# A change to a kernel

A Trainium2 kernel in raw Bass. Each change is traced through the code before it is run; then its result is given, and at the end why.

## The inputs

From the reference program:

~~~python
D_MODEL = 1024
BATCH = 1
SEQ = 1024
DEPTH = 2
RET_HEADS = 4
RET_DK = 128
RET_DV = 256
RET_CHUNK = 128
RET_THETA = 10000.0
DIL_HEADS = 8
DIL_HD = 64
DIL_PAIRS = ((128, 1), (512, 4), (2048, 16))
DIL_BLOCK = 128
ROPE_THETA = 500000.0
ROPE_DIMS = DIL_HD // 4
GDN_HEADS = 8
GDN_DK = 128
GDN_DV = 128
GDN_CHUNK = 64
GDN_CONV = 4
D_FF = 2816
FFN_CONV = 3
DN_ALPHA = (2.0 * DEPTH) ** 0.25
DN_BETA = (8.0 * DEPTH) ** -0.25
EPS = 1e-5
N_EVEN = (DEPTH + 1) // 2
N_ODD = DEPTH // 2
RET_QK_W = RET_HEADS * RET_DK
RET_V_W = RET_HEADS * RET_DV
DIL_W = DIL_HEADS * DIL_HD
EV_IN = 2 * RET_QK_W + 2 * RET_V_W + 3 * DIL_W
EV_MIX = RET_V_W + DIL_W
GDN_W = GDN_HEADS * GDN_DK
OD_IN = 4 * GDN_W + 2 * GDN_HEADS
kernel_name = "hybrid_retention_dilated_gdn_deepnorm"
F32 = jnp.float32
_drawn_inputs = setup_inputs
def setup_inputs(seed: int = 0) -> dict:
    key = jax.random.key(seed)
    ks = jax.random.split(key, 20)
    nrm = lambda kk, shape, scale: jax.random.normal(kk, shape, F32) * scale
    x = nrm(ks[0], (BATCH, SEQ, D_MODEL), 1.0)
    start = jax.random.randint(ks[1], (BATCH, 1), 0, 4096, dtype=jnp.int32)
    positions = start + jnp.arange(SEQ, dtype=jnp.int32)[None, :]
    ev_w_in = nrm(ks[2], (N_EVEN, D_MODEL, EV_IN), D_MODEL ** -0.5)
    ev_w_out = nrm(ks[3], (N_EVEN, EV_MIX, D_MODEL), EV_MIX ** -0.5 * DN_BETA)
    od_w_in = nrm(ks[4], (N_ODD, D_MODEL, OD_IN), D_MODEL ** -0.5)
    od_conv_w = nrm(ks[5], (N_ODD, GDN_CONV, 3 * GDN_W), GDN_CONV ** -0.5)
    od_a_log = jnp.log(jax.random.uniform(ks[6], (N_ODD, GDN_HEADS), F32, 1.0, 16.0))
    dt = jnp.exp(jax.random.uniform(ks[7], (N_ODD, GDN_HEADS), F32, math.log(1e-3), math.log(1e-1)))
    od_dt_bias = dt + jnp.log(-jnp.expm1(-dt))
    od_norm_w = 1.0 + nrm(ks[8], (N_ODD, GDN_DV), 0.02)
    od_w_out = nrm(ks[9], (N_ODD, GDN_W, D_MODEL), GDN_W ** -0.5 * DN_BETA)
    ffn_w_up = nrm(ks[10], (DEPTH, D_MODEL, 2 * D_FF), D_MODEL ** -0.5)
    ffn_conv_w = nrm(ks[11], (DEPTH, FFN_CONV, 2 * D_FF), FFN_CONV ** -0.5)
    ffn_conv_b = nrm(ks[12], (DEPTH, 2 * D_FF), 0.01)
    ffn_w_down = nrm(ks[13], (DEPTH, D_FF, D_MODEL), D_FF ** -0.5 * DN_BETA)
    ln1_g = 1.0 + nrm(ks[14], (DEPTH, D_MODEL), 0.02)
    ln1_b = nrm(ks[15], (DEPTH, D_MODEL), 0.01)
    ln2_g = 1.0 + nrm(ks[16], (DEPTH, D_MODEL), 0.02)
    ln2_b = nrm(ks[17], (DEPTH, D_MODEL), 0.01)
    return {"x": x, "positions": positions, "ev_w_in": ev_w_in, "ev_w_out": ev_w_out,
            "od_w_in": od_w_in, "od_conv_w": od_conv_w, "od_a_log": od_a_log,
            "od_dt_bias": od_dt_bias, "od_norm_w": od_norm_w, "od_w_out": od_w_out,
            "ffn_w_up": ffn_w_up, "ffn_conv_w": ffn_conv_w, "ffn_conv_b": ffn_conv_b,
            "ffn_w_down": ffn_w_down, "ln1_g": ln1_g, "ln1_b": ln1_b,
            "ln2_g": ln2_g, "ln2_b": ln2_b}
def setup_inputs(seed=0):
    import zlib
    import numpy as np
    out = dict(_drawn_inputs(seed))
    spreads = {}
    factors = {'od_norm_w': 24.525, 'ffn_conv_b': 8.0, 'ln1_b': 3.571, 'ln2_b': 3.768}
    for name, (base, spread) in spreads.items():
        noise = np.random.default_rng([zlib.crc32(name.encode()), seed]).standard_normal(out[name].shape)
        drawn = base * np.exp(spread * noise) if base else spread * noise
        out[name] = __import__('jax').numpy.asarray(drawn.astype(out[name].dtype))
    for name, factor in factors.items():
        out[name] = (out[name] * factor).astype(out[name].dtype)
    return out
~~~

## The kernel

This version passes the check below. Parts that the changes do not touch are left out, as marked.

~~~python
from contextlib import ExitStack
import numpy as np
import concourse.bass as bass
import concourse.mybir as mybir
from concourse.alu_op_type import AluOpType as ALU
P = 128
SEQ = 1024
D = 1024
TT = SEQ // P
KD = D // P
NB = 512
HALF_T = TT // 2
# ... lines 13 to 57 left out
def project_tokens(nc, name, xhi, xlo, w, n_tiles, out, x_dram=None, beside=None, func=ACT.Copy):
    with ExitStack() as ctx:
# ... lines 60 to 147 left out
        def _(dve):
            def split_x(h, k):
                dve.wait_ge(x_hi_ready, h * KD + k + 1)
                dve.tensor_tensor(xlo[:, k, half(h)], x_raw[:, k, half(h)], f32(xhi[:, k, half(h)]),
                                  ALU.subtract).then_inc(x_lo_ready, 1)
            def split_lo(n, with_x=False):
                for k in range(KD):
                    dve.wait_ge(hi_ready, KD * n + k + 1)
                    dve.tensor_tensor(w_lo[:, k], w_raw[:, k], f32(w_hi[:, k]), ALU.subtract).then_inc(lo_ready, 1)
# ... lines 157 to 203 left out
def ffn_up(nc, name, xhi, xlo, w, taps_dram, h):
    with ExitStack() as ctx:
# ... lines 206 to 272 left out
        def _(dve):
# ... lines 274 to 276 left out
            def split_lo(j, s):
                dve.wait_ge(hi_ready, j + 1)
                dve.tensor_tensor(w_lo[:, s], w_raw[:], f32(w_hi[:, s]), ALU.subtract).then_inc(lo_ready, 1)
# ... lines 280 to 303 left out
def project_out(nc, name, a, k_tiles, w, resid, gain, bias, ident, out, hi=None, lo=None):
    with ExitStack() as ctx:
# ... lines 306 to 357 left out
        def _(sp):
# ... lines 359 to 367 left out
            sp.dma_start(gain_b[:], gain.broadcast_to([P, D])).then_inc(affine_in, 16)
            sp.dma_start(bias_b[:], bias.broadcast_to([P, D])).then_inc(affine_in, 16)
# ... lines 370 to 437 left out
        def _(dve):
            dve.sem_inc(lo_ready, 4)
            dve.memset(power[:], -0.5).then_inc(power_set, 1)
            def split_lo(hf, k, s):
                step = hf * k_tiles + k
                dve.wait_ge(hi_ready, 2 * step + 1)
                dve.tensor_tensor(a_lo[:, s], a[:, ds(k, 1), hf * HALF:(hf + 1) * HALF].rearrange("p a t -> p (a t)"),
                                  f32(a_hi[:, s]), ALU.subtract).then_inc(lo_ready, 1)
                dve.wait_ge(hi_ready, 2 * step + 2)
                dve.tensor_tensor(w_lo[:, s], w_raw[:, s], f32(w_hi[:, s]), ALU.subtract).then_inc(lo_ready, 1)
# ... lines 448 to 461 left out
            def centre(t):
                dve.wait_ge(moments, t + 1)
                dve.scalar_tensor_tensor(out=y[:, t], in0=y[:, t], scalar=mean_var[:, t, 0:1], in1=gain_b[:],
                                         op0=ALU.subtract, op1=ALU.mult).then_inc(centred, 1)
# ... lines 466 to 470 left out
            def turned_lo(t):
                if hi is not None:
                    tok = slice(t * P, (t + 1) * P)
                    dve.wait_ge(hi_copied, t + 1)
                    dve.tensor_tensor(lo[:, :, tok], turned_ps(t), f32(hi[:, :, tok]), ALU.subtract).then_inc(lo_copied, 1)
# ... lines 476 to 540 left out
def rotary_tables(sc, positions, inv_freq, cos, sin):
# ... lines 542 to 550 left out
    def loads(sp):
        sp.dma_start(pos_i[:], positions).then_inc(loaded, 16)
        sp.dma_start(inv[:], inv_freq.broadcast_to([P, ROT])).then_inc(loaded, 16)
    def reduce_angles(dve):
# ... lines 555 to 561 left out
        then_wait(dve.tensor_tensor(ang[:], pos[:].unsqueeze(2).broadcast_to([P, TT, ROT]),
                                    inv[:].unsqueeze(1).broadcast_to([P, TT, ROT]), ALU.mult))
# ... lines 564 to 594 left out
    return mask.astype(np.float32), np.concatenate([xi, zeta], 1).astype(np.float32), [float(x) for x in np.exp(P * lg)]
# ... lines 596 to 609 left out
def retention(nc, hp, mask_dram, factor_dram, chunk_decay, ident, cos, sin, a, dil_q, dil_k):
# ... lines 611 to 613 left out
    with ExitStack() as ctx:
# ... lines 615 to 634 left out
        bank = sc.psum("bank", [P, 8, NB])
        t_ps = bank[:, 0:3].rearrange("p b n -> p (b n)").rearrange("p (h t) -> p h t", t=P)
# ... lines 637 to 687 left out
        def _(dve):
# ... lines 689 to 695 left out
            def cosines(n, s):
                heads = qk[:, s].rearrange("p (h d) -> p h d", d=RET_DK)
                c = cos[:, ds(n, 1), 0:ROT_A].broadcast_to([P, 2 * H, ROT_A])
# ... lines 699 to 702 left out
            def rotate(n, s):
# ... lines 704 to 707 left out
                dve.tensor_tensor(rot[:, s, :, 0:ROT_A], prod[:, 0], prod[:, 2], ALU.subtract).then_inc(rot_done, 1)
# ... lines 709 to 735 left out
        def _(pool):
# ... lines 737 to 740 left out
            def rotate(n, s):
                heads = qk[:, s].rearrange("p (h d) -> p h d", d=RET_DK)
                sn = sin[:, ds(n, 1), 0:ROT_A].broadcast_to([P, 2 * H, ROT_A])
# ... lines 744 to 749 left out
                cb = cos[:, ds(n, 1), ROT_A:ROT].broadcast_to([P, NBH, ROT_B])
                sb = sin[:, ds(n, 1), ROT_A:ROT].broadcast_to([P, NBH, ROT_B])
# ... lines 752 to 755 left out
                pool.tensor_tensor(d1, prod_b[:, 0], prod_b[:, 2], ALU.subtract).then_inc(qk_rot, 1)
# ... lines 757 to 759 left out
                pool.tensor_tensor(scaled[:], rot[:, s], factor[:].unsqueeze(2).broadcast_to([P, 2 * H, RET_DK]),
# ... lines 761 to 775 left out
        def _(pe):
# ... lines 777 to 780 left out
            def output(n):
                pe.wait_ge(y_done, 8 + 4 * n + 4)
                for c in range(2 * H):
                    mm = pe.transpose(t_ps[:, c], y[:, c // 2, (c % 2) * P:(c % 2 + 1) * P], ident[:])
                mm.then_inc(y_turned, 1)
            def body(n, s, prev, one, two):
# ... lines 787 to 789 left out
                for h in range(2 * H):
                    pe.transpose(t_ps[:, h], rot[:, s, h], ident[:])
                pe.wait_ge(scaled_done, 2 + n + 1)
                for h in range(H):
                    mm = pe.transpose(t_ps[:, 2 * H + h], scaled[:, h], ident[:])
# ... lines 795 to 808 left out
                for c in range(NBH // 4):
                    mm = pe.transpose(t_ps[:, 2 * H + c], small[:, s, c * P:(c + 1) * P], ident[:])
# ... lines 811 to 826 left out
        def _(act):
# ... lines 828 to 830 left out
            def output(n):
                act.wait_ge(y_turned, 1 + n + 1)
                act.copy(a[:, 0:2 * H, ds(n * P, P)], t_ps[:, 0:2 * H]).then_inc(y_copied, 1)
            def body(n, s, prev, one, two):
# ... lines 835 to 839 left out
                act.copy(feat[:], t_ps).then_inc(feat_ready, 1)
                act.wait_ge(dq_turned, n + 1)
                act.mul(dil_q[:, :, ds(n * P, P)], t_ps[:, 2 * H:3 * H], DIL_HD ** -0.5).then_inc(dq_copied, 1)
# ... lines 843 to 882 left out
def dilated(nc, hp, masks, ident, parts, q_t, k_t, a):
# ... lines 884 to 888 left out
    with ExitStack() as ctx:
# ... lines 890 to 905 left out
        bank = sc.psum("bank", [P, 8, NB])
# ... lines 907 to 995 left out
        def _(pe):
# ... lines 997 to 1010 left out
            def turn_probs(u, high):
                for h in range(H // 2):
                    for b in range(0 if has_before(u) else 1, 2):
                        mm = pe.transpose(pt_ps[:, 2 * h + b], probs[:, u % 2, high * (H // 2) + h, b * P:(b + 1) * P],
                                          ident[:])
                mm.then_inc(pt_high if high else pt_low, 1)
# ... lines 1017 to 1050 left out
        def _(act):
            def exps(u, high):
                for h in range(H // 2 * high, H // 2 * (high + 1)):
# ... lines 1054 to 1057 left out
            def copy_probs(u, high):
                act.wait_ge(pt_high if high else pt_low, u + 1)
                half = slice(H, 2 * H) if high else slice(0, H)
                act.copy(own(probs_t[:, half], has_before(u)), own(pt_ps, has_before(u))
                         ).then_inc(high_copied if high else low_copied, 1)
# ... lines 1063 to 1068 left out
            for u in range(UNITS):
                for high in range(2):
                    copy_probs(u, high)
                    if u + 1 < UNITS:
                        exps(u + 1, high)
# ... lines 1074 to 1080 left out
        def _(dve):
# ... lines 1082 to 1099 left out
            def differences(t):
# ... lines 1101 to 1114 left out
                dve.tensor_tensor(weight[:, t % 2], peaks, top[:, t % 2].unsqueeze(1).broadcast_to([P, 3, H]), ALU.subtract
# ... lines 1116 to 1154 left out
        def _(pool):
# ... lines 1156 to 1160 left out
            for t in range(TT):
                pool.wait_ge(weighed, t + 1)
                pool.tensor_tensor(gathered[:, :, t], gathered[:, :, t],
                                   weight[:, t % 2].unsqueeze(3).broadcast_to([P, 3, H, DIL_OUT]), ALU.mult).then_inc(scaled, 1)
                pool.wait_ge(inverted, t + 1)
                pool.tensor_tensor(y[:, t], total[:, t % 2, :, 0:DIL_HD], inverse[:, t % 2].broadcast_to([P, H, DIL_HD]),
                                   ALU.mult).then_inc(y_done, 1)
def conv_tokens(nc, name, xhi, xlo, w, taps_dram, ident, n_tiles, feat, out, sumsq):
    QK, Q = 2 * GDN_HEADS, GDN_HEADS
    with ExitStack() as ctx:
# ... lines 1171 to 1276 left out
        def _(dve):
            def split_lo(j):
                dve.wait_ge(hi_ready, j + 1)
                dve.tensor_tensor(w_lo[:, j % 2], w_raw[:, j % 2], f32(w_hi[:, j % 2]), ALU.subtract).then_inc(lo_ready, 1)
# ... lines 1281 to 1295 left out
def project_decay(sc, lent, xhi, xlo, w_dram, a_log, dt_bias, upper, ident, gates, sumsq, gc_rows):
# ... lines 1297 to 1324 left out
    def loads(sp):
        sp.dma_start(w_raw[:], w_dram).then_inc(loaded, 16)
        sp.dma_start(rate[:], a_log.broadcast_to([P, H])).then_inc(loaded, 16)
        sp.dma_start(dt[:], dt_bias.broadcast_to([P, H])).then_inc(loaded, 16)
# ... lines 1329 to 1361 left out
        act.activation(exp_all[:], exp_all[:], ACT.Exp).then_inc(a_step, 1)
        act.wait_ge(d_step, 25)
        act.dma_start(c_next[0:P - 1], c[1:P]).then_inc(shifted, 16)
        act.wait_ge(gc_stored, 16)
    def lengths(pool):
        pool.memset(half[:], 0.5).then_inc(len_step, 1)
        pool.tensor_scalar(k_len[:], k_sumsq, 1e-6, None, ALU.add).then_inc(len_step, 1)
        pool.wait_ge(len_step, 2)
        pool.tensor_tensor(k_len[:], k_len[:], half[:], ALU.pow).then_inc(len_step, 1)
        pool.tensor_scalar(q_eps[:], q_sumsq, GDN_DK * EPS, GDN_DK * 1e-6 * EPS, ALU.mult, ALU.add).then_inc(len_step, 1)
        pool.wait_ge(shifted, 16)
        pool.tensor_tensor(cc[:], c[:], c_next[:], ALU.mult).then_inc(len_step, 1)
    def split_lo(dve):
        dve.wait_ge(split, 1)
        dve.tensor_tensor(w_lo[:], w_raw[:], f32(w_hi[:]), ALU.subtract).then_inc(split, 1)
    def gate_steps(dve):
        count = [0]
        def step(op):
            count[0] += 1
            op.then_inc(d_step, 1)
            dve.wait_ge(d_step, count[0])
        step(dve.memset(ones[:], 1.0))
        step(dve.memset(c_next[:], 0.0))
        dve.wait_ge(rows_done, 1)
        for hf in range(2):
            dve.tensor_copy(rows[:, hf * HALF:(hf + 1) * HALF], lent[hf][0:2 * H]).then_inc(rows_copied, 1)
        dve.wait_ge(projected, 1)
        step(dve.tensor_tensor(t[4][:], acc[:, :, H:2 * H], dt[:].unsqueeze(1).broadcast_to([P, TT, H]), ALU.add))
        step(dve.tensor_scalar(t[1][:], t[4][:], -1.0, None, ALU.mult))
        step(dve.tensor_tensor(t[1][:], t[1][:], t[4][:], ALU.min))
        step(dve.tensor_copy(t[0][:], acc[:, :, 0:H]))
        dve.wait_ge(a_step, 2)
        step(dve.tensor_scalar(t[2][:], t[1][:], 1.0, None, ALU.add))
        step(dve.tensor_scalar(t[5][:], t[2][:], -1.0, None, ALU.add))
        step(dve.tensor_scalar(t[6][:], t[5][:], 0.0, None, ALU.is_equal))
        step(dve.tensor_tensor(t[5][:], t[5][:], t[6][:], ALU.add))
        step(dve.reciprocal(t[5][:], t[5][:]))
        dve.wait_ge(a_step, 4)
        step(dve.tensor_tensor(t[3][:], t[3][:], t[5][:], ALU.mult))
        step(dve.tensor_tensor(t[3][:], t[3][:], t[6][:], ALU.add))
        step(dve.tensor_tensor(t[3][:], t[3][:], t[1][:], ALU.mult))
        step(dve.tensor_scalar(t[4][:], t[4][:], 0.0, None, ALU.max))
        step(dve.tensor_tensor(t[4][:], t[4][:], t[3][:], ALU.add))
        step(dve.tensor_tensor(t[4][:], t[4][:], rate[:].unsqueeze(1).broadcast_to([P, TT, H]), ALU.mult))
        step(dve.tensor_scalar(g[:], t[4][:], -1.0, None, ALU.mult))
        step(dve.tensor_scalar(t[7][:], t[0][:], 1.0, None, ALU.add))
        dve.reciprocal(beta[:], t[7][:]).then_inc(split, 1)
        dve.wait_ge(summed, 1)
        step(dve.tensor_copy(gc[:].rearrange("p t h -> p (t h)"), sums))
        dve.tensor_copy(exp_all[:].rearrange("p t h -> p (t h)"), whole).then_inc(split, 1)
        step(dve.tensor_tensor(exp_rest[:].rearrange("p t h -> p (t h)"), whole,
                               gc[:].rearrange("p t h -> p (t h)"), ALU.subtract))
        step(dve.tensor_copy(turned_gc[:], turned_sums))
        step(dve.tensor_scalar(c[:], k_sumsq, 1e-6, None, ALU.add))
        step(dve.reciprocal(c[:], c[:]))
        dve.wait_ge(split, 4)
        step(dve.tensor_tensor(c[:], c[:], beta[:], ALU.mult))
    return Beside(loads=loads, act_early=split_hi, dve_early=split_lo, pe_early=project, pe_between=turn,
                  dve_late=gate_steps, act_late=exponentials, pe_halfway=sum_chunks, pool=lengths)
LEVELS = 6
BLK = P // 2
def delta_constants():
    i = np.arange(P)
    upper = (i[None, :] >= i[:, None]).astype(np.float32)
    r, j = i[:, None] % BLK, np.arange(BLK)[None, :]
    first = -((r // 2 == j // 2) & (r < j)).astype(np.float32)
    unit = (r == j).astype(np.float32)
    joins = []
    for level in range(1, LEVELS):
        b = 2 ** level
        joins.append((r // (2 * b) == j // (2 * b)) & (r % (2 * b) >= b) & (j % (2 * b) < b))
    return upper, np.stack([first, unit]), np.stack(joins).astype(np.float32)
# ... lines 1434 to 1441 stand in the diff
        x = sc.sbuf("x", [P, 2, 2 * H, P])
        x_t = sc.sbuf("x_t", [P, 2, 2 * H, P])
        gate = sc.sbuf("gate", [P, 2, H, P])
        gc_row = sc.sbuf("gc_row", [P, 2, H, P])
        exp_row = sc.sbuf("exp_row", [P, H, P])
        decay = sc.sbuf("decay", [P, H, P])
        b_mat = sc.sbuf("b_mat", [P, 2, H, P])
        attn = sc.sbuf("attn", [P, 2, H, P])
        k_d = sc.sbuf("k_d", [P, 2, H, P])
        v_s = sc.sbuf("v_s", [P, H, P])
        k_et = sc.sbuf("k_et", [P, H, P])
        q_et = sc.sbuf("q_et", [P, 2, H, P])
        first_c = sc.sbuf("first_c", [P, H, BLK])
        unit_c = sc.sbuf("unit_c", [P, H, BLK])
        xt = sc.sbuf("xt", [P, H, P])
        xt_blk = sc.sbuf("xt_blk", [P, 2, H, BLK])
        x_blk = sc.sbuf("x_blk", [P, H, BLK])
        t_m = sc.sbuf("t_m", [P, H, BLK])
        u = sc.sbuf("u", [P, H, P])
        v_new = sc.sbuf("v_new", [P, H, P])
        state = sc.sbuf("state", [P, 2, H, P])
        state_d = sc.sbuf("state_d", [P, H, P])
        y = sc.sbuf("y", [P, H, P])
        squares = sc.sbuf("squares", [P, H, P])
        gated = sc.sbuf("gated", [P, H, P])
        weight = sc.sbuf("weight", [P, P])
        hidden = sc.sbuf("hidden", [P, P])
        first = sc.sbuf("first", [P, 2, BLK])
        joins = sc.sbuf("joins", [P, LEVELS - 1, BLK])
        neg_gc = sc.sbuf("neg_gc", [P, TT, H])
        power = sc.sbuf("power", [P, H])
        o_sumsq = sc.sbuf("o_sumsq", [P, H])
        o_norm = sc.sbuf("o_norm", [P, H])
        bank = sc.psum("bank", [P, 8, NB])
# ... lines 1476 to 1481 stand in the diff
        consts_in = sc.sem("consts_in")
        consts_set = sc.sem("consts_set")
        x_in = [sc.sem(f"x_in{s}") for s in range(2)]
        x_t_in = [sc.sem(f"x_t_in{s}") for s in range(2)]
        gc_in = [sc.sem(f"gc_in{s}") for s in range(2)]
        gate_in = [sc.sem(f"gate_in{s}") for s in range(2)]
        decay_cut, decay_exp, exp_row_done = sc.sem("decay_cut"), sc.sem("decay_exp"), sc.sem("exp_row_done")
        kk_done, b_done = sc.sem("kk_done"), sc.sem("b_done")
        qk_done, attn_done = sc.sem("qk_done"), sc.sem("attn_done")
        diag_done, first_done, start_done = sc.sem("diag_done"), sc.sem("first_done"), sc.sem("start_done")
        x_done, x_copied = sc.sem("x_done"), sc.sem("x_copied")
        tiles_seen = sc.sem("tiles_seen")
        t_done, tm_done = sc.sem("t_done"), sc.sem("tm_done")
        d_done, xt_done, x_joined = sc.sem("d_done"), sc.sem("xt_done"), sc.sem("x_joined")
        xt_zeroed, xt_placed = sc.sem("xt_zeroed"), sc.sem("xt_placed")
        k_d_done, v_s_done = sc.sem("k_d_done"), sc.sem("v_s_done")
        k_et_done, q_et_done = sc.sem("k_et_done"), sc.sem("q_et_done")
        ks_done, u_done = sc.sem("ks_done"), sc.sem("u_done")
        v_done, v_copied = sc.sem("v_done"), sc.sem("v_copied")
        kv_done, state_done, state_d_done = sc.sem("kv_done"), sc.sem("state_done"), sc.sem("state_d_done")
        o_done, y_copied = sc.sem("o_done"), sc.sem("y_copied")
        o_squared, o_summed, o_norm_step = sc.sem("o_squared"), sc.sem("o_summed"), sc.sem("o_norm_step")
        weighted, gated_done, y_done = sc.sem("weighted"), sc.sem("gated_done"), sc.sem("y_done")
        y_turned, out_copied = sc.sem("y_turned"), sc.sem("out_copied")
        block = ctx.enter_context(nc.Block())
        def per_head(ap, width=P):
# ... lines 1508 to 1513 stand in the diff
            return range(q * HG, (q + 1) * HG)
        @block.sync
        def _(sp):
            def load_chunk(m):
                s = m % 2
                if m > 1:
                    sp.wait_ge(decay_cut, m - 1)
                    sp.wait_ge(exp_row_done, m - 1)
                sp.dma_start(gc_row[:, s].rearrange("p h t -> p (h t)"),
                             gc_rows[m * H:(m + 1) * H].rearrange("(a h) t -> a (h t)", a=1).broadcast_to([P, H * P])
                             ).then_inc(gc_in[s], 16)
                if m > 1:
                    sp.wait_ge(kk_done, 2 * (m - 1))
                    sp.wait_ge(qk_done, 2 * (m - 1))
                    sp.wait_ge(k_et_done, m - 1)
                    sp.wait_ge(q_et_done, m - 1)
                sp.dma_start(x_t[:, s], feat[:, :, m * P:(m + 1) * P].rearrange("h d t -> d h t")).then_inc(x_t_in[s], 16)
                if m > 1:
                    sp.wait_ge(k_d_done, H * (m - 1))
                    sp.wait_ge(v_s_done, H * (m - 1))
                sp.dma_start(x[:, s].rearrange("p h d -> p (h d)"), kv[m]).then_inc(x_in[s], 16)
            def load_gate(m):
                if m > 1:
                    sp.wait_ge(gated_done, m - 1)
                sp.dma_start(gate[:, m % 2].rearrange("p h d -> p (h d)"), gate_dram[m * P:(m + 1) * P, :]
                             ).then_inc(gate_in[m % 2], 16)
            load_chunk(0)
            sp.dma_start(first[:], first_dram.rearrange("l p n -> p l n")).then_inc(consts_in, 16)
            sp.dma_start(joins[:], joins_dram.rearrange("l p n -> p l n")).then_inc(consts_in, 16)
            sp.dma_start(weight[:], norm_w.broadcast_to([P, P])).then_inc(consts_in, 16)
            load_chunk(1)
            for m in range(2, TT):
                load_gate(m - 2)
                load_chunk(m)
            load_gate(TT - 2)
            load_gate(TT - 1)
        @block.tensor
        def _(pe):
            def kk(m, q):
                pe.wait_ge(x_t_in[m % 2], 16 * (m // 2) + 16)
                if m > 0:
                    pe.wait_ge(u_done, 2 * (m - 1) + q + 1)
                for h in in_group(q):
                    mm = pe.matmul(c_ps[q][:, h % HG], x_t[:, m % 2, H + h], x_t[:, m % 2, H + h], start=True, stop=True)
                mm.then_inc(kk_done, 1)
            def qk(m, q):
                if m == 1:
                    pe.wait_ge(attn_done, q + 1)
                if m > 1:
                    pe.wait_ge(y_copied, 2 * (m - 2) + q + 1)
                for h in in_group(q):
                    mm = pe.matmul(d4_ps[q][:, h % HG], x_t[:, m % 2, H + h], x_t[:, m % 2, h], start=True, stop=True)
                mm.then_inc(qk_done, 1)
            def first_x(m):
                pe.wait_ge(start_done, m + 1)
                if m > 0:
                    pe.wait_ge(x_joined, JV * m)
                pe.sem_inc(tiles_seen, 1)
                for q in range(2):
                    for h in in_group(q):
                        for half in (low, high):
                            mm = pe.matmul(first_ps[q][half, h % HG], xt_blk[half, m % 2, h], ident[half, half], start=True, stop=True)
                    mm.then_inc(x_done, 1)
            def products_b(n, l, q):
                if l == 1:
                    pe.wait_ge(x_copied, 2 * n + q + 1)
                    pe.wait_ge(b_done, 2 * n + q + 1)
# ... lines 1581 to 1587 stand in the diff
                    if l == LEVELS:
                        mm = pe.matmul(t_ps[q][high, h % HG], b[low, h, high], x_blk[low, h], start=True, stop=True)
# ... lines 1590 to 1605 stand in the diff
                for h in in_group(q):
                    if l == LEVELS:
                        mm = pe.matmul(d_ps[q][low, h % HG], t_m[high, h], xt_blk[high, s, h], start=True, stop=True)
                    else:
                        for half in (low, high):
# ... lines 1611 to 1617 stand in the diff
                if n > 1:
                    pe.wait_ge(out_copied, n - 1)
                else:
                    pe.wait_ge(b_done, 2 * n + q + 1)
                for h in in_group(q):
                    mm = pe.matmul(c_ps[q][:, h % HG], k_et[:, h], state[:, n % 2, h], start=True, stop=True)
                mm.then_inc(ks_done, 1)
            def outputs(n, q):
                s = n % 2
                pe.wait_ge(q_et_done, n + 1)
                pe.wait_ge(attn_done, 2 * n + q + 1)
                pe.wait_ge(v_copied, 2 * n + q + 1)
                if n + 1 < TT:
                    pe.wait_ge(state_done, 2 + 2 * n + q + 1)
                else:
                    pe.wait_ge(y_copied, 2 * (n - 1) + q + 1)
                for h in in_group(q):
                    pe.matmul(d4_ps[q][:, h % HG], q_et[:, s, h], state[:, s, h], start=True, stop=False)
                    mm = pe.matmul(d4_ps[q][:, h % HG], attn[:, s, h], v_new[:, h], start=False, stop=True)
                mm.then_inc(o_done, 1)
            def new_values(n, q):
# ... lines 1639 to 1645 stand in the diff
            def turn_out(n):
                pe.wait_ge(y_done, H * (n + 1))
                if n + 2 < TT:
                    pe.wait_ge(b_done, 2 * (n + 2) + 2)
                elif n + 2 == TT:
                    pe.wait_ge(u_done, 2 * TT)
                else:
                    pe.wait_ge(out_copied, TT - 1)
                for h in range(H):
                    mm = pe.transpose(c_both[:, h], gated[:, h], ident[:])
                mm.then_inc(y_turned, 1)
            def key_values(n, q):
                pe.wait_ge(k_d_done, H * (n + 1))
                pe.wait_ge(v_copied, 2 * n + q + 1)
                pe.wait_ge(attn_done, 2 * (n + 1) + q + 1)
                for h in in_group(q):
                    mm = pe.matmul(d4_ps[q][:, h % HG], k_d[:, n % 2, h], v_new[:, h], start=True, stop=True)
                mm.then_inc(kv_done, 1)
            for q in range(2):
                kk(0, q)
            for q in range(2):
                qk(0, q)
            first_x(0)
            for q in range(2):
                products_b(0, 1, q)
            for n in range(TT):
                more = n + 1 < TT
                if n > 0:
                    for q in range(2):
                        key_values(n - 1, q)
                for l in range(1, LEVELS + 1):
                    if l > 1:
                        for q in range(2):
                            products_b(n, l, q)
                    if l == 2:
                        k_state(n, 1)
                    if l == 3 and n > 0:
                        outputs(n - 1, 1)
                    if l == 4 and more:
                        kk(n + 1, 1)
                    if l == 5 and more:
                        qk(n + 1, 1)
                    if l == LEVELS and more:
                        first_x(n + 1)
                    for q in range(2):
                        products_x(n, l, q)
                    if l == 1:
                        k_state(n, 0)
                    if l == 2 and n > 0:
                        outputs(n - 1, 0)
                    if l == 3 and more:
                        kk(n + 1, 0)
                    if l == 4 and more:
                        qk(n + 1, 0)
                    if l == LEVELS and n > 0:
                        turn_out(n - 1)
                for q in range(2):
                    new_values(n, q)
                if more:
                    for q in range(2):
                        products_b(n + 1, 1, q)
            for q in range(2):
                outputs(TT - 1, q)
            turn_out(TT - 1)
        @block.scalar
        def _(act):
            def decays(m):
                s = m % 2
                act.wait_ge(gc_in[s], 16 * (m // 2) + 16)
                act.wait_ge(decay_cut, m + 1)
                for h in range(H):
                    act.activation(decay[:, h], decay[:, h], ACT.Exp, bias=neg_gc[:, m, h:h + 1]).then_inc(decay_exp, 1)
                if m > 0:
                    act.wait_ge(k_et_done, m)
                    act.wait_ge(q_et_done, m)
                act.activation(exp_row[:], gc_row[:, s], ACT.Exp).then_inc(exp_row_done, 1)
            def copy_y(n):
                for q in range(2):
                    act.wait_ge(o_done, 2 * n + q + 1)
                    if q == 0 and n > 0:
                        act.wait_ge(gated_done, n)
                        act.wait_ge(o_squared, n)
                    act.copy(group(y, q), d4_ps[q]).then_inc(y_copied, 1)
                act.wait_ge(y_copied, 2 * n + 2)
                if n > 0:
                    act.wait_ge(o_summed, n)
                act.activation(squares[:], y[:], ACT.Square, scale=GDN_DV ** -0.5).then_inc(o_squared, 1)
            def fade_state(n):
                act.wait_ge(state_done, 2 + 2 * n)
                for h in range(H):
                    act.activation(state_d[:, h], state[:, n % 2, h], ACT.Copy, scale=exp_all[:, n, h:h + 1]).then_inc(state_d_done, 1)
            def scale_values(m):
                act.wait_ge(x_in[m % 2], 16 * (m // 2) + 16)
                if m > 0:
                    act.wait_ge(u_done, 2 * m)
                for h in range(H):
                    act.activation(v_s[:, h], x[:, m % 2, H + h], ACT.Copy, scale=k_len[:, m, h:h + 1]).then_inc(v_s_done, 1)
            def scale_rows(m):
                if m > 1:
                    act.wait_ge(kv_done, 2 * (m - 1))
                for h in range(H):
                    act.activation(k_d[:, m % 2, h], x[:, m % 2, h], ACT.Copy, scale=exp_rest[:, m, h:h + 1]).then_inc(k_d_done, 1)
            def finish_outputs(n):
                act.wait_ge(gated_done, n + 1)
                act.wait_ge(o_norm_step, 2 * n + 2)
# ... lines 1751 to 1757 stand in the diff
                    act.copy(xt[half, :, half], xt_blk[half, n % 2]).then_inc(xt_placed, 1)
            def copy_v(n):
                if n > 0:
                    act.wait_ge(kv_done, 2 * n)
                    act.wait_ge(o_done, 2 * n)
                for q in range(2):
                    act.wait_ge(v_done, 2 * n + q + 1)
                    act.copy(group(v_new, q), v_ps[q]).then_inc(v_copied, 1)
            def copy_x(m):
                if m > 0:
                    act.wait_ge(t_done, LV * m)
                for q in range(2):
                    act.wait_ge(x_done, 2 * m + q + 1)
                    act.copy(group(x_blk, q), first_ps[q]).then_inc(x_copied, 1)
            def copy_out(n):
                act.wait_ge(y_turned, n + 1)
                act.copy(a[:, 0:H, n * P:(n + 1) * P], c_both).then_inc(out_copied, 1)
            act.wait_ge(consts_set, 1)
            decays(0)
            scale_values(0)
            copy_x(0)
            scale_rows(0)
            for n in range(TT):
                more = n + 1 < TT
                if more:
                    decays(n + 1)
                    fade_state(n)
                if n > 0:
                    copy_y(n - 1)
                if more:
                    scale_values(n + 1)
                    scale_rows(n + 1)
                if n > 0:
                    finish_outputs(n - 1)
                place_blocks(n)
                if more:
                    copy_x(n + 1)
                copy_v(n)
                if n > 0:
                    copy_out(n - 1)
            copy_y(TT - 1)
            finish_outputs(TT - 1)
            copy_out(TT - 1)
        @block.vector
        def _(dve):
            dve.tensor_scalar(neg_gc[:], gc[:], -1.0, None, ALU.mult).then_inc(consts_set, 1)
            dve.memset(power[:], -0.5).then_inc(consts_set, 1)
            dve.tensor_scalar(hidden[:], upper[:], HIDDEN, -HIDDEN, ALU.mult, ALU.add).then_inc(consts_set, 1)
            dve.memset(xt[high, :, low], 0.0).then_inc(xt_zeroed, 1)
            for q in range(2):
                dve.memset(group(state[:, 0], q), 0.0).then_inc(state_done, 1)
            dve.wait_ge(consts_in, 48)
            def decayed_keys(m, q):
                dve.wait_ge(kk_done, 2 * m + q + 1)
                dve.wait_ge(decay_exp, H * (m + 1))
                if m > 1:
                    dve.wait_ge(t_done, LV * (m - 1))
                dve.tensor_tensor(group(b_mat[:, m % 2], q), c_ps[q], group(decay, q), ALU.mult).then_inc(b_done, 1)
            def decayed_queries(m, q):
                dve.wait_ge(qk_done, 2 * m + q + 1)
# ... lines 1818 to 1840 stand in the diff
                if n > 0:
                    dve.wait_ge(v_done, 2 * n)
                dve.tensor_tensor(group(u, q), group(v_s, q), c_ps[q], ALU.subtract).then_inc(u_done, 1)
            def next_state(n, q):
                dve.wait_ge(kv_done, 2 * n + q + 1)
                dve.wait_ge(state_d_done, H * (n + 1))
                if n > 0:
                    dve.wait_ge(o_done, 2 * n)
                dve.tensor_tensor(group(state[:, 1 - n % 2], q), group(state_d, q), d4_ps[q], ALU.add).then_inc(state_done, 1)
            def sum_outputs(n):
                dve.wait_ge(o_squared, n + 1)
                if n > 0:
                    dve.wait_ge(o_norm_step, 2 * n)
                dve.tensor_reduce(o_sumsq[:], squares[:], AX.X, ALU.add).then_inc(o_summed, 1)
            for q in range(2):
                decayed_keys(0, q)
            for q in range(2):
                decayed_queries(0, q)
# ... lines 1859 to 1866 stand in the diff
                    if l == 2:
                        rests(n, 1)
                    if l == 4 and more:
                        decayed_keys(n + 1, 0)
                    if l == 5 and more:
# ... lines 1872 to 1879 stand in the diff
                        sum_outputs(n - 1)
                    if l == 4 and more:
                        decayed_keys(n + 1, 1)
            sum_outputs(TT - 1)
        @block.gpsimd
        def _(pool):
            def cut_decay(m):
                pool.wait_ge(gc_in[m % 2], 16 * (m // 2) + 16)
                if m > 0:
                    pool.wait_ge(b_done, 2 * m)
                    pool.wait_ge(attn_done, 2 * m)
                pool.tensor_tensor(decay[:], gc_row[:, m % 2], heads(hidden[:]), ALU.add).then_inc(decay_cut, 1)
            def diagonals(m):
                if m > 0:
                    pool.wait_ge(start_done, m)
                pool.tensor_tensor(first_c[:], heads(first[:, 0]), per_head(cc[:, m], BLK), ALU.mult).then_inc(diag_done, 1)
                pool.tensor_tensor(unit_c[:], heads(first[:, 1]), per_head(c[:, m], BLK), ALU.mult).then_inc(diag_done, 1)
            def scale_keys(m):
                pool.wait_ge(exp_row_done, m + 1)
                pool.wait_ge(x_t_in[m % 2], 16 * (m // 2) + 16)
                if m > 0:
                    pool.wait_ge(ks_done, 2 * m)
                pool.tensor_tensor(k_et[:], x_t[:, m % 2, H:2 * H], exp_row[:], ALU.mult).then_inc(k_et_done, 1)
            def scale_queries(m):
                if m > 1:
                    pool.wait_ge(o_done, 2 * (m - 1))
                pool.tensor_tensor(q_et[:, m % 2], x_t[:, m % 2, 0:H], exp_row[:], ALU.mult).then_inc(q_et_done, 1)
            def start(m):
                s = m % 2
                pool.wait_ge(b_done, 2 * m + 2)
                pool.wait_ge(diag_done, 2 * m + 2)
                if m > 1:
                    pool.wait_ge(xt_placed, 2 * (m - 1))
                pool.wait_ge(k_et_done, m + 1)
                pool.wait_ge(q_et_done, m + 1)
                for i, half in enumerate((low, high)):
                    pool.tensor_tensor(xt_blk[half, s], b_mat[half, s, :, half], first_c[half], ALU.mult).then_inc(first_done, 1)
                    pool.wait_ge(first_done, 2 * m + i + 1)
                pool.tensor_tensor(xt_blk[:, s], xt_blk[:, s], unit_c[:], ALU.add).then_inc(start_done, 1)
            def weigh_gate(n):
                pool.wait_ge(gate_in[n % 2], 16 * (n // 2) + 16)
                pool.tensor_tensor(gate[:, n % 2], gate[:, n % 2], heads(weight[:]), ALU.mult).then_inc(weighted, 1)
            def gate_outputs(n):
                pool.wait_ge(weighted, n + 1)
                pool.wait_ge(y_copied, 2 * n + 2)
                if n > 0:
                    pool.wait_ge(y_turned, n)
                pool.tensor_tensor(gated[:], y[:], gate[:, n % 2], ALU.mult).then_inc(gated_done, 1)
            def output_norm(n):
                pool.wait_ge(o_summed, n + 1)
                if n > 0:
                    pool.wait_ge(y_done, H * n)
                pool.tensor_tensor(o_norm[:], o_sumsq[:], q_eps[:, n], ALU.add).then_inc(o_norm_step, 1)
                pool.wait_ge(o_norm_step, 2 * n + 1)
                pool.tensor_tensor(o_norm[:], o_norm[:], power[:], ALU.pow).then_inc(o_norm_step, 1)
            pool.wait_ge(consts_set, 3)
            pool.wait_ge(consts_in, 48)
            cut_decay(0)
            diagonals(0)
            scale_keys(0)
            scale_queries(0)
            start(0)
            for n in range(TT):
                more = n + 1 < TT
                if more:
                    cut_decay(n + 1)
                    diagonals(n + 1)
                    scale_keys(n + 1)
                if n > 0:
                    weigh_gate(n - 1)
                    gate_outputs(n - 1)
                if more:
# ... lines 1952 to 2091 left out
~~~

## The check

Each version is built for the chip and then run in the instruction-level simulator with its race detector on. The run must end, and the outputs must be finite and agree with the reference within bounds. A version can fail by a data race, a semaphore race, a deadlock, NaN or inf, wrong values, a read of memory that it has not written, or a refusal by the build. The simulator fills memory that was never written with NaN and refuses most reads of bytes that still belong to an earlier tile. The race detector takes semaphore waits and drains, with what follows from them, as order. Queue order serves between TensorE's matmuls and transposes, except in the row-tile case below; on another engine it does not order a compute instruction's write after an earlier compute instruction's read, whatever the distance. It also counts as data races, when nothing orders them, two engines on one PSUM bank and 32-partition quadrant, reads included; two matmuls from different row tiles of one tiling mode into one bank and quadrant; and two Pool instructions in which different Q7 cores both read or both write the same 16 partitions, the cores being counted from each operand's start partition. A wait on an engine's compute instruction covers its earlier compute instructions. Most reads of SBUF or PSUM bytes last written under another tensor's name are refused, padding included.

## Change 1, to the kernel above

~~~diff
--- before.py
+++ after.py
@@ -1434,8 +1434,8 @@
 def delta_rule(nc, feat, kv, gc_rows, gate_dram, norm_w, first_dram, joins_dram, upper, ident, gates, a):
     H = GDN_HEADS
     HG = H // 2
-    LV = 2 * LEVELS
-    JV = 2 * (LEVELS - 1)
+    LV = LEVELS
+    JV = LEVELS - 1
     beta, g, gc, exp_rest, exp_all, c, cc, k_len, q_eps = gates
     with ExitStack() as ctx:
         sc = Scope(nc, ctx, "gdn")
@@ -1476,6 +1476,7 @@
         fours = [bank[:, i].rearrange("p (h t) -> p h t", t=P) for i in range(8)]
         halves = bank[:].rearrange("p b (e h t) -> p b e h t", h=HG, t=BLK)
         t_ps, d_ps, e_ps, first_ps = ([halves[:, b + q, e] for q in range(2)] for b, e in ((0, 0), (2, 0), (2, 1), (2, 1)))
+        t_two, d_two, e_two = (halves[:, b:b + 2, e] for b, e in ((0, 0), (2, 0), (2, 1)))
         v_ps, c_ps, d4_ps = fours[2:4], fours[4:6], fours[6:8]
         c_both = bank[:, 4:6].rearrange("p b (h t) -> p (b h) t", t=P)
         low, high = slice(0, BLK), slice(BLK, P)
@@ -1508,6 +1509,8 @@
             return ap.unsqueeze(2).broadcast_to([ap.shape[0], ap.shape[1], width])
         def heads(ap):
             return ap.unsqueeze(1).broadcast_to([ap.shape[0], H, ap.shape[-1]])
+        def both(ap):
+            return ap.rearrange("p (q h) t -> p q h t", q=2)
         def group(ap, q):
             return ap[:, q * HG:(q + 1) * HG]
         def in_group(q):
@@ -1581,7 +1584,7 @@
                     if n > 0:
                         pe.wait_ge(tm_done, LV * n)
                 else:
-                    pe.wait_ge(x_joined, JV * n + 2 * (l - 2) + q + 1)
+                    pe.wait_ge(x_joined, JV * n + l - 1)
                 pe.sem_inc(tiles_seen, 1)
                 b = b_mat[:, n % 2]
                 for h in in_group(q):
@@ -1590,16 +1593,17 @@
                     else:
                         for half in (low, high):
                             mm = pe.matmul(t_ps[q][half, h % HG], b[half, h, half], x_blk[half, h], start=True, stop=True)
-                mm.then_inc(t_done, 1)
+                if q == 1:
+                    mm.then_inc(t_done, 1)
             def products_x(n, l, q):
                 s = n % 2
-                pe.wait_ge(tm_done, LV * n + 2 * (l - 1) + q + 1)
+                pe.wait_ge(tm_done, LV * n + l)
                 if l == 1:
                     pe.wait_ge(x_copied, 2 * n + 2)
                     if n > 0:
                         pe.wait_ge(v_copied, 2 * (n - 1) + q + 1)
                 else:
-                    pe.wait_ge(xt_done, LV * n + 2 * (l - 2) + q + 1)
+                    pe.wait_ge(xt_done, LV * n + l - 1)
                 if l == LEVELS and n + 1 < TT:
                     pe.wait_ge(x_copied, 2 * (n + 1) + q + 1)
                 pe.sem_inc(tiles_seen, 1)
@@ -1611,7 +1615,8 @@
                             pe.matmul(d_ps[q][half, h % HG], t_m[half, h], xt_blk[half, s, h], start=True, stop=True)
                         for half in (low, high):
                             mm = pe.matmul(e_ps[q][half, h % HG], xt_blk[half, s, h], t_m[half, h], start=True, stop=True)
-                mm.then_inc(d_done, 1)
+                if q == 1:
+                    mm.then_inc(d_done, 1)
             def k_state(n, q):
                 pe.wait_ge(k_et_done, n + 1)
                 pe.wait_ge(state_done, max(2, 2 * n + q + 1))
@@ -1639,7 +1644,7 @@
                 pe.wait_ge(u_done, 2 * n + q + 1)
                 pe.wait_ge(xt_zeroed, 1)
                 pe.wait_ge(xt_placed, 2 * n + 2)
-                pe.wait_ge(xt_done, LV * n + LV - 2 + q + 1)
+                pe.wait_ge(xt_done, LV * n + LV)
                 for h in in_group(q):
                     mm = pe.matmul(v_ps[q][:, h % HG], xt[:, h], u[:, h], start=True, stop=True)
                 mm.then_inc(v_done, 1)
@@ -1751,7 +1756,7 @@
                 for h in range(H):
                     act.activation(gated[:, h], gated[:, h], ACT.Copy, scale=o_norm[:, h:h + 1]).then_inc(y_done, 1)
             def place_blocks(n):
-                act.wait_ge(xt_done, LV * n + LV - 2)
+                act.wait_ge(xt_done, LV * n + LV - 1)
                 if n > 0:
                     act.wait_ge(v_done, 2 * n)
                 for half in (low, high):
@@ -1818,23 +1823,22 @@
                 if m > 1:
                     dve.wait_ge(o_done, 2 * (m - 1))
                 dve.tensor_tensor(group(attn[:, m % 2], q), d4_ps[q], group(decay, q), ALU.mult).then_inc(attn_done, 1)
-            def mask_products(n, l, q):
-                dve.wait_ge(t_done, LV * n + 2 * (l - 1) + q + 1)
+            def mask_products(n, l):
+                dve.wait_ge(t_done, LV * n + l)
                 if l == LEVELS:
-                    dve.tensor_scalar(group(t_m[high], q), t_ps[q][high], -1.0, None, ALU.mult).then_inc(tm_done, 1)
+                    dve.tensor_scalar(both(t_m[high]), t_two[high], -1.0, None, ALU.mult).then_inc(tm_done, 1)
                 else:
-                    dve.tensor_tensor(group(t_m, q), t_ps[q], joins[:, l - 1].unsqueeze(1).broadcast_to([P, HG, BLK]),
+                    dve.tensor_tensor(both(t_m[:]), t_two, joins[:, l - 1].unsqueeze(1).unsqueeze(1).broadcast_to([P, 2, HG, BLK]),
                                       ALU.mult).then_inc(tm_done, 1)
-            def join(n, l, q):
-                s = n % 2
-                dve.wait_ge(d_done, LV * n + 2 * (l - 1) + q + 1)
+            def join(n, l):
+                dve.wait_ge(d_done, LV * n + l)
                 if l == LEVELS:
                     if n > 0:
                         dve.wait_ge(v_done, 2 * n)
-                    dve.tensor_copy(group(xt[low, :, high], q), d_ps[q][low]).then_inc(xt_done, 1)
+                    dve.tensor_copy(both(xt[low, :, high]), d_two[low]).then_inc(xt_done, 1)
                 else:
-                    dve.tensor_tensor(group(xt_blk[:, s], q), group(xt_blk[:, s], q), d_ps[q], ALU.subtract).then_inc(xt_done, 1)
-                    dve.tensor_tensor(group(x_blk, q), group(x_blk, q), e_ps[q], ALU.subtract).then_inc(x_joined, 1)
+                    dve.tensor_tensor(both(x_blk[:]), both(x_blk[:]), e_two, ALU.subtract).then_inc(x_joined, 1)
+                    dve.tensor_tensor(both(xt_blk[:, n % 2]), both(xt_blk[:, n % 2]), d_two, ALU.subtract).then_inc(xt_done, 1)
             def rests(n, q):
                 dve.wait_ge(ks_done, 2 * n + q + 1)
                 dve.wait_ge(v_s_done, H * (n + 1))
@@ -1859,8 +1863,7 @@
             for n in range(TT):
                 more = n + 1 < TT
                 for l in range(1, LEVELS + 1):
-                    for q in range(2):
-                        mask_products(n, l, q)
+                    mask_products(n, l)
                     if l == 1 and n > 0:
                         for q in range(2):
                             next_state(n - 1, q)
@@ -1872,8 +1875,7 @@
                         decayed_queries(n + 1, 0)
                     if l == LEVELS and more:
                         decayed_queries(n + 1, 1)
-                    for q in range(2):
-                        join(n, l, q)
+                    join(n, l)
                     if l == 1:
                         rests(n, 0)
                     if l == 3 and n > 0:
~~~

### Trace

1. The diff, in order.
   - `LV` becomes 6 and `JV` becomes 5, so `t_done`, `tm_done`, `d_done` and `xt_done` count one per level, and `x_joined` one per level below `LEVELS`.
   - New views `t_two` (banks 0-1, half 0), `d_two` (banks 2-3, half 0) and `e_two` (banks 2-3, half 1).
   - New helper `both`, splitting the head axis as (2, 4).
   - `products_b`: the `x_joined` wait becomes `JV * n + l - 1`; `t_done` is raised only at q = 1.
   - `products_x`: the `tm_done` and `xt_done` waits are recounted; `d_done` is raised only at q = 1.
   - `new_values` waits `xt_done` for `LV * n + LV`; `place_blocks` waits for `LV * n + LV - 1`.
   - `mask_products` and `join` handle both groups in one instruction. Below `LEVELS`, `join` now runs the `x_blk` update first and the `xt_blk` update second.
   - The DVE loop drops two `for q` loops.

2. Shapes and legality. `bank` is [P, 8, 512], and `halves` splits each 512 into e = 2, h = 4, t = 64. `t_two` is [128, 2, 4, 64] with free steps 512, 64, 1. `both(t_m[:])` is [128, 2, 4, 64]. `joins[:, l - 1].unsqueeze(1).unsqueeze(1)` broadcasts to the same shape with steps 0, 0, 1. Each operand has three free dimensions, within the 3-D patterns that the Trainium skill names for a two-tensor VectorE operation (DVE: scalar operands, raw-bit mode, write accounting and state across instructions).
   - At level 6, `both(xt[low, :, high])` is [64, 2, 4, 64] from partition 0, as is `d_two[low]`. `both(t_m[high])` and `t_two[high]` both start at partition 64.
   - Each `tensor_tensor` has only one PSUM input, and all outputs are fp32 SBUF tensors by the visible declarations. Nothing here looks refused.

3. Counts, chunk 0. `products_b(0, 1, q)` runs for q = 0 and 1 and raises `t_done` to 1 on the last matmul. `mask_products(0, 1)` waits for 0 + 1 and raises `tm_done` to 1. `products_x(0, 1, q)` waits `tm_done` 1 and raises `d_done` to 1. `join(0, 1)` waits for 1 and raises `x_joined` and `xt_done` to 1. `products_b(0, 2, q)` waits `x_joined` 0 + 2 - 1 = 1. `products_x(0, 2, q)` waits `xt_done` 1. Level 6: `products_b` waits `x_joined` 5, `products_x` waits `xt_done` 5, and `join(0, 6)` raises `xt_done` to 6, which `new_values(0)` awaits.

4. Counts, chunk 3 and chunk 7. At n = 3, level 1 waits `tm_done` 18, the end of chunk 2. `place_blocks(3)` waits `xt_done` 23, the fifth join. At n = 7, `new_values` waits 48, the total of eight times six. `copy_x(m)` waits `t_done` 6m, all of chunk m - 1, and `decayed_keys(m)` waits 6(m - 1). Does a single increment cover the q = 0 group? It comes from the last matmul in program order, and matmuls complete in program order, so it covers both. No deadlock appears: each of these waits is met by an earlier step of the same level or by an earlier level.

5. Is bank 0 or 1 written while DVE reads it? The read is in `mask_products(n, l)`. The next write, `products_b(n, l + 1)`, waits `x_joined` from `join(n, l)`, a later DVE instruction; a wait covers earlier ones. The level 1 write of the next chunk waits `tm_done` of the previous chunk's level 6. These banks close.

6. Are banks 2 and 3 protected in the same way? Their DVE readers are the instructions of `join`, two of them below `LEVELS`. The new order is `x_blk` from `e_two` with `.then_inc(x_joined, 1)`, then `xt_blk` from `d_two` with `.then_inc(xt_done, 1)`. So `xt_done` covers both reads, while `x_joined` covers only the first. Every PE writer gated by `x_joined` needs examining.
   - `products_b` uses `x_joined` but writes banks 0-1 and reads `x_blk`; it does not touch `xt_blk`. It closes.
   - `products_x(n, l)` for l > 1 waits `xt_done` of the preceding join, covering the `e_two` read too. It closes.
   - `new_values` writes `v_ps`, banks 2-3, after `xt_done` 6n + 6. It closes.
   - `first_x(m)` writes `first_ps`, which is banks 2-3, half 1, all four quadrants over the two halves. Its waits are `start_done` m + 1 and `x_joined` `JV * m`. This one remains.

7. `first_x(1)` by hand. It is issued at n = 0, l = 6, after `products_b(0, 6, 1)` and before `products_x(0, 6, 0)`. It waits `x_joined` 5, reached when the `x_blk` instruction of `join(0, 5)` completes. The next DVE instruction, the `xt_blk` update of `join(0, 5)`, then reads `d_two` in banks 2-3 on all 128 partitions. `products_b(0, 6)` needs the same `x_joined` 5, so nothing holds PE back there.

8. Could `start_done` 2 order it? `start(1)` on Pool waits `b_done` 4, `diag_done` 4, `k_et_done` 2 and `q_et_done` 2. `b_done` 4 comes from `decayed_keys(1, 1)`, issued on DVE after `join(0, 4)` and before `mask_products(0, 5)`. It cannot cover a read in `join(0, 5)`. The other two Pool counts depend on loads, `exp_row` and earlier matmuls, not on `xt_done` 5. The following `products_x(0, 6)` does wait `xt_done` 5, but it sits behind `first_x` on PE. The old order put the `xt_blk` read before the `x_joined` increment, so that wait closed it; the swap removes the cover.

9. Do disjoint columns rescue it? `first_ps` is half 1 and `d_two` half 0 of the same bank. The Trainium skill (PSUM — Partial Sum Buffer) states that a TensorE write and a VectorE read of one bank and quadrant collide even at disjoint columns. The check counts two engines on a bank and quadrant as a data race. The pair recurs at each n from 0 to 6, since `more` holds there.

10. Remaining places. `copy_x` reads banks 2-3 after `x_done`, so it inherits the same uncovered interval. `products_x` at level 6 waits `x_copied` for its own bank, and `join(n, 6)` follows both groups. `place_blocks` reads `xt_blk` after the fifth `xt_done`, which is its last update. The values themselves would be right if the banks did not collide.

11. Forecast. Counts, shapes and liveness hold. The fault met first should be the unordered pair of `first_x(n + 1)` writing banks 2-3 and the second instruction of `join(n, 5)` reading them, a PSUM bank conflict lacking any ordering edge.

Verdict before the run: it fails with a data race (chance of passing: 4 in 100).

### Result

The version failed with a data race.

~~~text
PsumBankConflict: PSUM bank conflict (core 0): PE WRITE(gdn_bank) and the earlier DVE READ(gdn_bank) both use PSUM bank 2, partitions 0-31, and nothing orders them: the earlier instruction is DVE instruction #1324 and engine PE is only synchronized with DVE instructions through #1323.
Prior Instruction I-14084 : DVE TensorTensor out=[dt.float32@gdn_xt_blk_set:[[1024, 128], [1, 512]]] in=[dt.float32@gdn_xt_blk_set:[[1024, 128], [1, 512]], dt.float32@gdn_bank_set+1024:[[4096, 128], [512, 2], [1, 256]]] op=AluOpType.subtract  update:S[gdn_xt_done]++1
Current Instruction I-10289 :  PE Matmult out=[dt.float32@gdn_bank_set+1280:[[4096, 64], [1, 64]]] in=[dt.float32@top_ident_set:[[128, 64], [1, 64]], dt.float32@gdn_xt_blk_set+512:[[1024, 64], [1, 64]]] start_tensor_calc=True stop_tensor_calc=True tile_size=(64, 64) tile_position=(0, 0) 
~~~

## Trying a fix

Trace steps 6 and 7 already found this. DVE #1324 is the `xt_blk` update raising `xt_done`; `x_joined` orders PE only through #1323, and the matmul in `first_x` writes bank 2, partitions 0-31. The repair here makes `first_x` wait for the fifth `xt_done` of the chunk in which it is issued, `LV * m - 1`, which keeps the new order in `join`.

~~~diff
--- before.py
+++ after.py
@@ -1571,5 +1571,5 @@
                 pe.wait_ge(start_done, m + 1)
                 if m > 0:
-                    pe.wait_ge(x_joined, JV * m)
+                    pe.wait_ge(xt_done, LV * m - 1)
                 pe.sem_inc(tiles_seen, 1)
                 for q in range(2):
~~~

For m = 1 the wait is `xt_done` 5, raised by the second instruction of `join(0, 5)`, so both bank reads are covered. The fifth increment waits for `d_done` 5, raised by `products_x(0, 5, 1)` ahead of `first_x`, and the sixth waits for `d_done` 6, which comes from matmuls behind `first_x`, so there is neither a deadlock nor a racing increment. For m = 7 the count is 41, the fifth join of chunk 6. The other writers of banks 2-3 already wait on `xt_done`. The remaining risk is a second fault that the first one hid. Chance of passing: 90 in 100.

The patched version passed the check.

The run confirms that the patched version passes the check; it was not run on a chip. The patch cures the fault and keeps the new order in `join`. It gives up only the overlap of `first_x` with the `xt_blk` update; putting that update first again would also mend it. The forecast's "The other writers of banks 2-3 already wait on `xt_done`" is false for `products_x(n, 1)`, which waits `tm_done`, `x_copied` and, for n > 0, `v_copied`.

## Why change 1 failed

The rule is that two engines on one PSUM bank and 32-partition quadrant need an ordering edge; it stands in the check and in the Trainium skill (PSUM — Partial Sum Buffer). Before the change the `xt_blk` update preceded each `x_joined` increment, so the wait covered it. By that page an overlap on a chip raises `PSUM_COLLISION` and mostly gives the reader wrong data, even at disjoint columns; not run.

The trace in hindsight. The forecast before the first run was right. Steps 6 to 8 decided it, and their conclusion holds. Step 8 miscounts one thing: besides `b_done`, `start(1)` waits on three Pool counts before its first instruction, not two. The one it passes over, `diag_done` 4, comes from `diagonals(1)`, which waits only for `start_done` 1, so it does not cover a read in `join(0, 5)` either.

One claim proved false: step 10 says that `copy_x` inherits the uncovered interval. On ACT, `copy_x(n + 1)` is issued after `place_blocks(n)`, which waits `xt_done` for `LV * n + LV - 1`, so both reads of `join(n, 5)` were already covered there; only `first_x` was exposed. Recounted: `x_joined` 5 and `xt_done` 5 for chunk 0, `tm_done` 18 and `xt_done` 23 for chunk 3, 48 in all.

Step 2's "all outputs are fp32 SBUF tensors by the visible declarations" rests on the left-out `Scope`; the printed declarations name no dtype, and the message shows float32 for `xt_blk` and the bank. The result confirms step 9: disjoint columns of a bank do not help. The pass of the patched version bears out the counts and shapes of steps 2 to 4, which the first fault had kept from being run to the end.

To carry over. When a change reorders two instructions on one engine that raise different semaphores, list every waiter on the semaphore that now fires earlier, and check whether it, or anything ordered after it, relied on that wait to cover the other instruction's reads and writes. In SBUF look at least at the same bytes, and between two Pool instructions also at the same 16 partitions; in PSUM look, across engines and between matmuls from different row tiles of one tiling mode, anywhere in the same bank and quadrant.
